# A change to a kernel

A Trainium2 kernel in Tile for eight cores. Each change is traced through the code before it is run; then its result is given, and at the end why.

## The inputs

From the reference program:

~~~python
D_MODEL = 1024
BATCH = 1
SEQ = 2048
DEPTH = 1
D_MIX = D_MODEL
D_CONV = D_MIX // 2
CONV_HEADS = 8
CONV_WIDTH = 3
D_POOL = D_MIX - D_CONV
POOL_WINDOWS = (2, 4, 8, 16)
N_POOL_GROUPS = len(POOL_WINDOWS)
D_POOL_GROUP = D_POOL // N_POOL_GROUPS
D_IN_PROJ = 3 * D_CONV + D_POOL
N_EXPERT_GROUPS = 4
EXPERTS_PER_GROUP = 8
N_EXPERTS = N_EXPERT_GROUPS * EXPERTS_PER_GROUP
TOP_K = 2
D_EXPERT = D_MODEL // 2
EXPERT_BLOCK = 128
D_PLE = 256
DEEPNORM_ALPHA = (2 * DEPTH) ** 0.25
DEEPNORM_BETA = (8 * DEPTH) ** -0.25
LN_EPS = 1e-5
kernel_name = "hybrid_conv_pool_hmoe_encoder"
_drawn_inputs = setup_float32
def setup_float32(seed: int = 0) -> dict:
    key = jax.random.key(0)
    ks = jax.random.split(key, 32)
    L, D = DEPTH, D_MODEL
    def nrm(k, shape, scale):
        return jax.random.normal(k, shape, jnp.float32) * scale
    return {
        "x": nrm(ks[0], (BATCH, SEQ, D), 1.0),
        "p": nrm(ks[1], (DEPTH, BATCH, SEQ, D_PLE), 1.0),
        "ln0_g": 1.0 + nrm(ks[2], (D,), 0.02),
        "ln0_b": nrm(ks[3], (D,), 0.02),
        "w_in": nrm(ks[4], (L, D, D_IN_PROJ), D ** -0.5),
        "b_in": nrm(ks[5], (L, D_IN_PROJ), 0.02),
        "conv_w": nrm(ks[6], (L, CONV_WIDTH, D_CONV), CONV_WIDTH ** -0.5),
        "pool_w": nrm(ks[7], (L, N_POOL_GROUPS, D_POOL_GROUP, D_POOL_GROUP), D_POOL_GROUP ** -0.5),
        "pool_scale": 1.0 + nrm(ks[8], (L, D_POOL), 0.02),
        "w_o": nrm(ks[9], (L, D_MIX, D), DEEPNORM_BETA * D_MIX ** -0.5),
        "ln1_g": 1.0 + nrm(ks[10], (L, D), 0.02),
        "ln1_b": nrm(ks[11], (L, D), 0.02),
        "w_router_group": nrm(ks[12], (L, D, N_EXPERT_GROUPS), D ** -0.5),
        "b_router_group": nrm(ks[13], (L, N_EXPERT_GROUPS), 0.01),
        "w_router_expert": nrm(ks[14], (L, N_EXPERT_GROUPS, D, EXPERTS_PER_GROUP), D ** -0.5),
        "b_router_expert": nrm(ks[15], (L, N_EXPERT_GROUPS, EXPERTS_PER_GROUP), 0.01),
        "w1": nrm(ks[16], (L, N_EXPERTS, D, D_EXPERT), D ** -0.5),
        "w3": nrm(ks[17], (L, N_EXPERTS, D, D_EXPERT), D ** -0.5),
        "w2": nrm(ks[18], (L, N_EXPERTS, D_EXPERT, D), DEEPNORM_BETA * D_EXPERT ** -0.5),
        "w_ple_gate": nrm(ks[19], (L, D, D), D ** -0.5),
        "b_ple_gate": nrm(ks[20], (L, D), 0.02),
        "w_ple_proj": nrm(ks[21], (L, D_PLE, D), DEEPNORM_BETA * D_PLE ** -0.5),
        "ln2_g": 1.0 + nrm(ks[22], (L, D), 0.02),
        "ln2_b": nrm(ks[23], (L, D), 0.02),
    }
def setup_float32(seed=0):
    import zlib
    import numpy as np
    out = dict(_drawn_inputs(seed))
    spreads = {}
    factors = {'b_in': 14.907,
     'pool_scale': 16.711,
     'b_router_group': 26.774,
     'b_router_expert': 21.541,
     'b_ple_gate': 29.364,
     'ln2_g': 22.755,
     'ln2_b': 23.357,
     'ln0_b': 4.147}
    for name, (base, spread) in spreads.items():
        noise = np.random.default_rng([zlib.crc32(name.encode()), seed]).standard_normal(out[name].shape)
        drawn = base * np.exp(spread * noise) if base else spread * noise
        out[name] = __import__('jax').numpy.asarray(drawn.astype(out[name].dtype))
    for name, factor in factors.items():
        out[name] = (out[name] * factor).astype(out[name].dtype)
    return out
def setup_inputs():
    return {k: jnp.asarray(v).astype(jnp.bfloat16) for k, v in setup_float32(0).items()}
~~~

## The kernel

This version passes the check below. Parts that the changes do not touch are left out, as marked.

~~~python
import numpy as np
import concourse.bass as bass
import concourse.tile as tile
from concourse import mybir
from concourse.libnrt import PhysicalAddress
from concourse.replica_groups import get_dma_mask_from_physical, logical_to_physical_core_id
from concourse.kernels.custom_comms.mesh import tile_mesh_allgather_device, tile_mesh_alltoall_device
F32 = mybir.dt.float32
BF = mybir.dt.bfloat16
I32 = mybir.dt.int32
U32 = mybir.dt.uint32
F16 = mybir.dt.float16
OP = mybir.AluOpType
ACT = mybir.ActivationFunctionType
AX = mybir.AxisListType
ALPHA = float(2 ** 0.25)
EPS = 1e-5
RG = [list(range(8))]
WINDOWS = (2, 4, 8, 16)
def input_shard_spec():
    return {"p": (None, None, ("core_a", "core_b", "hbm"), None)}
def _tables():
# ... lines 23 to 25 left out
    off = 0
    def put(name, a):
        nonlocal off
        a = np.asarray(a, np.float32)
        parts.append(a)
        cols[name] = (off, off + a.shape[1])
        off += a.shape[1]
# ... lines 33 to 52 left out
    return np.concatenate(parts, axis=1).astype(np.float32), cols, core, sel
def kernel(tc, ins, outs):
    nc = tc.nc
    V, S, G, T = nc.vector, nc.scalar, nc.gpsimd, nc.tensor
# ... lines 57 to 64 left out
    with es:
        cp = es.enter_context(tc.tile_pool(name="const", bufs=1))
        wp = es.enter_context(tc.tile_pool(name="wts", bufs=13))
        xr = es.enter_context(tc.tile_pool(name="xr", bufs=1))
        sb = es.enter_context(tc.tile_pool(name="sb", bufs=2))
        sm = es.enter_context(tc.tile_pool(name="small", bufs=2))
        dp = es.enter_context(tc.tile_pool(name="dram", bufs=1, space=bass.MemoryType.DRAM))
        pp = es.enter_context(tc.tile_pool(name="psum", bufs=6, space=bass.MemoryType.PSUM))
        pc = es.enter_context(tc.tile_pool(name="psumc", bufs=2, space=bass.MemoryType.PSUM))
        chain = ("fp_", "tp1", "lg", "mt", "mp", "rk", "ip", "tpp")
        def bank(shape, dt, name):
            return (pc if name in chain else pp).tile(shape, dt, name=name, tag="b")
        x = ins["x"]
        xt = [cp.tile([128, 1024], BF, name=f"x{h}", tag="xs", bufs=2) for h in range(2)]
        xh = sb.tile([128, 1024], BF, name="xh", tag="t2", bufs=3)
        ct = cp.tile([128, tab.shape[1]], F32, name="ct")
        x0d = nc.sync.dma_start(out=xt[0][:], in_=x[0, bass.ds(pid * 256, 128), :])
        nc.scalar.dma_start(out=xh[0:8, :], in_=x[0, bass.ds((pid * 256 + 2040) % 2048, 8), :])
        nc.scalar.dma_start(out=xh[8:16, :], in_=x[0, bass.ds((pid * 256 + 256) % 2048, 8), :])
        x1d = nc.sync.dma_start(out=xt[1][:], in_=x[0, bass.ds(pid * 256 + 128, 128), :])
        nc.sync.dma_start(out=ct[:], in_=tab_d[:, :])
        def C(name):
            a, b = cols[name]
            return ct[:, a:b]
        stg = cp.tile([48, 128], BF, name="stg")
        r0 = 0
        for src in (ins["ln0_g"][:], ins["ln0_b"][:], ins["b_in"][0, :], ins["pool_scale"][0, :]):
# ... lines 92 to 95 left out
        fv = cp.tile([128, 48], F32, name="fv")
        g0T, b0T, binT, pscT = fv[:, 0:8], fv[:, 8:16], fv[:, 16:32], fv[:, 32:36]
        cwf = fv[:, 36:48].rearrange("p (j c) -> p j c", c=4)
        def rowvec(name, src, n=1024, eng=G, **kw):
            t_ = cp.tile([128, n], BF, name=name, **kw)
            eng.dma_start(out=t_[:], in_=src.unsqueeze(0).broadcast_to([128, n]))
            return t_
        paced = [x0d, x1d]
        def after(i, j, why):
            tc.add_manual_dep(i.ins, j.ins.name, mybir.DependencyInfo(mybir.DependencyClass.Sync, mybir.DependencyReason.DATA), reason=why)
        def behind(i, j):
            tc.add_manual_dep(i.ins, j.ins.name, mybir.DependencyInfo(mybir.DependencyClass.NoSync, mybir.DependencyReason.DATA), reason="order")
        gate = []
        def w_dma(dst, src):
            nk = src.shape[1]
            for q in range(2):
                ks = slice(q * nk // 2, (q + 1) * nk // 2)
                i = nc.sync.dma_start(out=dst[:, ks, :], in_=src[:, ks, :])
                if gate:
                    after(i, gate.pop(), "gate weights")
                if len(paced) >= 3:
                    after(i, paced[-3], "pace weights")
                paced.append(i)
        def load_w(src, name):
            t_ = wp.tile([128, 4096], BF, name=name, tag="w")
            w_dma(t_[:].rearrange("p (a n) -> p a n", n=src.shape[-1]), src)
            return t_
        win = {}
        for u in (3, 0, 2, 1):
            win[u] = load_w(ins["w_in"][0, :, u * 512:(u + 1) * 512].rearrange("(k p) n -> p k n", p=128), f"win{u}")
        crt = cp.tile([128, 66], F32, name="crt")
        G.dma_start(out=crt[:], in_=core_d[bass.ds(pid, 1), :].broadcast_to([128, 66]))
        pw = cp.tile([128, 4, 128], BF, name="pw")
        G.dma_start(out=pw[:], in_=ins["pool_w"][0].rearrange("g c d -> c g d"))
        wo = [load_w(ins["w_o"][0, u * 512:(u + 1) * 512, :].rearrange("(k p) n -> p k n", p=128), f"wo{u}") for u in range(2)]
        g0R = rowvec("g0R", ins["ln0_g"][:], tag="gb", bufs=2)
        b0R = rowvec("b0R", ins["ln0_b"][:], tag="gb", bufs=2)
        g1R = rowvec("g1R", ins["ln1_g"][0, :], eng=nc.sync)
        b1R = rowvec("b1R", ins["ln1_b"][0, :], eng=nc.sync)
        wrb = cp.tile([128, 8, 36], BF, name="wrb")
# ... lines 136 to 138 left out
        wr = cp.tile([128, 8, 36], F32, name="wr")
        G.tensor_copy(out=wr[:], in_=wrb[:])
        brb = cp.tile([128, 36], BF, name="brb")
        nc.sync.dma_start(out=brb[:, 0:4], in_=ins["b_router_group"][0:1, :].broadcast_to([128, 4]))
        nc.sync.dma_start(out=brb[:, 4:36], in_=ins["b_router_expert"][0].rearrange("g e -> (g e)").unsqueeze(0).broadcast_to([128, 32]))
        br = cp.tile([128, 36], F32, name="br")
        G.tensor_copy(out=br[:], in_=brb[:])
        bgr = cp.tile([1, 1024], BF, name="bgr")
        nc.sync.dma_start(out=bgr[:], in_=ins["b_ple_gate"][0:1, :])
        wpg = [load_w(ins["w_ple_gate"][0, u * 512:(u + 1) * 512, :].rearrange("(k p) n -> p k n", p=128), f"wpg{u}") for u in range(2)]
        wppt = wp.tile([128, 4096], BF, name="wpp", tag="w")
        wpp = wppt[:, 0:2048].rearrange("p (k n) -> p k n", n=1024)
        w_dma(wpp, ins["w_ple_proj"][0].rearrange("(k p) n -> p k n", p=128))
        pt = cp.tile([128, 2, 256], BF, name="pt")
        nc.sync.dma_start(out=pt[:], in_=ins["p"][0, 0].rearrange("(h p) c -> p h c", p=128))
        self_ = cp.tile([32, 4], F32, name="self")
        G.dma_start(out=self_[:], in_=sel_d[bass.ds(pid, 1), :, :].rearrange("o e g -> (o e) g"))
        selb = cp.tile([32, 4], BF, name="selb")
        G.tensor_copy(out=selb[:], in_=self_[:])
        XD = [dp.tile([1024, 1024], BF, name=f"X{h}") for h in range(2)]
        ew = {}
        et = {}
        def load_e(g, j):
            e = pid + g * 8
            src = ins[("w1", "w3", "w2")[j]][0, bass.ds(e, 1), :, :].rearrange("o (k p) n -> p (o k) n", p=128)
            et[g, j] = load_w(src, f"e{g}{j}")
            ew[g, j] = et[g, j][:].rearrange("p (k n) -> p k n", n=(512, 512, 1024)[j])
        for g, j in ((0, 0), (0, 1), (0, 2), (1, 0)):
            load_e(g, j)
        identb = cp.tile([128, 128], BF, name="identb")
        S.copy(out=identb[:], in_=C("ident"))
        ltrib = cp.tile([128, 128], BF, name="ltrib")
        G.tensor_copy(out=ltrib[:], in_=C("ltri"))
        onesb = cp.tile([128, 128], BF, name="onesb")
        G.memset(onesb[:], 1.0)
        def ln_mv(src, mv, n=128):
            st = sm.tile([128, 2, 6], F32, name="st")
            for i in range(2):
                V.bn_stats(out=st[:n, i, :], in_=src[:n, i * 512:(i + 1) * 512])
            V.bn_aggr(out=mv, in_=st[:n, :, :])
        def rsqrt(var, n):
            ve = sm.tile([128, 2, n], F32, name="ve")
            V.tensor_scalar(out=ve[:, 0, :], in0=var, scalar1=EPS, scalar2=None, op0=OP.add)
            it = sm.tile([128, n], I32, name="it")
            V.tensor_scalar(out=it[:], in0=ve[:, 0, :].bitcast(I32), scalar1=1, scalar2=None, op0=OP.logical_shift_right)
            rs = sm.tile([128, n], F32, name="rs")
            V.tensor_scalar(out=rs[:].bitcast(I32), in0=it[:], scalar1=-1.0, scalar2=float(0x5F1FFFF9), op0=OP.mult, op1=OP.add)
            V.tensor_scalar(out=ve[:, 1, :], in0=ve[:, 0, :], scalar1=-0.703952253, scalar2=None, op0=OP.mult)
            V.tensor_scalar(out=ve[:, 0, :], in0=ve[:, 0, :], scalar1=-0.5, scalar2=None, op0=OP.mult)
            nt = sm.tile([128, n], F32, name="nt")
            for j, c in ((1, 0.703952253 * 2.38924456), (0, 1.5)):
                if n == 1:
                    V.tensor_scalar(out=nt[:], in0=rs[:], scalar1=rs[:, 0:1], scalar2=ve[:, j, 0:1], op0=OP.mult, op1=OP.mult)
                else:
                    V.tensor_tensor(out=nt[:], in0=rs[:], in1=rs[:], op=OP.mult)
                    V.tensor_tensor(out=nt[:], in0=nt[:], in1=ve[:, j, :], op=OP.mult)
                V.scalar_tensor_tensor(out=rs[:], in0=nt[:], scalar=c, in1=rs[:], op0=OP.add, op1=OP.mult)
            return rs
        x0Tt = xr.tile([128, 4096], BF, name="x0T", tag="sB")
        x0T = x0Tt[:, 0:2176].rearrange("p (k n) -> p k n", n=272)
        mv3 = cp.tile([128, 3, 2], F32, name="mv3")
        V.memset(mv3[:], 1.0)
        for i, (src, n) in enumerate(((xt[0], 128), (xh, 16), (xt[1], 128))):
            ln_mv(src, mv3[:n, i, :], n)
        rs3 = rsqrt(mv3[:, :, 1], 3)
        fp_ = bank([128, 48], BF, "fp_")
        T.transpose(fp_[:], stg[:], identb[:48, :48])
        V.tensor_copy(out=fv[:], in_=fp_[:])
        nb = sm.tile([128, 1], F32, name="nb")
        V.scalar_tensor_tensor(out=nb[:], in0=mv3[:, 2, 0:1], scalar=-1.0, in1=rs3[:, 2:3], op0=OP.mult, op1=OP.mult)
        for i, (src, n) in enumerate(((xt[0], 128), (xh, 16), (xt[1], 128))):
            xn = sb.tile([128, 1024], BF, name="xn", tag="t2", bufs=3)
# ... lines 211 to 232 left out
        def resid(h):
            i = 2 * h
            a = cp.tile([128, 1024], F32, name=f"ax0_{h}")
            i_ = V.scalar_tensor_tensor(out=a[:], in0=xt[h][:], scalar=mv3[:, i, 0:1], in1=g0R[:], op0=OP.subtract, op1=OP.mult)
            behind(i_, last_ev)
            V.scalar_tensor_tensor(out=a[:], in0=a[:], scalar=rs3[:, i:i + 1], in1=b0R[:], op0=OP.mult, op1=OP.add)
            ax0.append(a)
        yTt = xr.tile([128, 4096], BF, name="yT", tag="sA")
        yT = yTt[:, 0:2048].rearrange("p (h k n) -> p h k n", h=2, k=8)
        def zmm(dst, u, c, xs):
            w = win[u][:].rearrange("p (k n) -> p k n", n=512)
            for k in range(8):
                T.matmul(dst, lhsT=w[:, k, c * 128:(c + 1) * 128], rhs=xs[:, k, :], start=(k == 0), stop=(k == 7))
        def mixer(h):
            xs = x0T[:, :, h * 128:h * 128 + 144]
            msk = crt[:, 64 + h:65 + h]
            e0 = 0 if h == 0 else 136
            u4 = sb.tile([128, 4, 144], F32, name="u4", bufs=1)
            for q in range(2):
                up = bank([128, 2, 144], F32, "up")
                for c in range(2):
                    zmm(up[:, c, :], 3, 2 * q + c, xs)
                for c in range(2):
                    S.activation(out=u4[:, 2 * q + c, :], in_=up[:, c, :], func=ACT.Identity, bias=binT[:, 12 + 2 * q + c:13 + 2 * q + c], scale=1.0)
            V.tensor_scalar(out=u4[:, :, e0:e0 + 8], in0=u4[:, :, e0:e0 + 8], scalar1=msk, scalar2=None, op0=OP.mult)
            hh = sb.tile([128, 4, 144], F32, name="hh", bufs=1)
            v = sb.tile([128, 4, 144], F32, name="v", bufs=1)
            y = sb.tile([128, 4, 128], F32, name="y", bufs=1)
            for c in range(4):
                    p_ = bank([128, 3, 144], F32, "pz")
                    for j, u in ((0, 0), (1, 2), (2, 1)):
                        zmm(p_[:, j, :], u, c, xs)
                    S.activation(out=hh[:, c, :], in_=p_[:, 0, :], func=ACT.Identity, bias=binT[:, c:c + 1], scale=1.0)
                    V.scalar_tensor_tensor(out=v[:, c, :], in0=p_[:, 1, :], scalar=binT[:, 8 + c:9 + c], in1=hh[:, c, :], op0=OP.add, op1=OP.mult)
                    V.tensor_scalar(out=v[:, c, e0:e0 + 8], in0=v[:, c, e0:e0 + 8], scalar1=msk, scalar2=None, op0=OP.mult)
                    S.activation(out=y[:, c, :], in_=v[:, c, 7:135], func=ACT.Copy, scale=cwf[:, 0, c:c + 1])
                    V.scalar_tensor_tensor(out=y[:, c, :], in0=v[:, c, 8:136], scalar=cwf[:, 1, c:c + 1], in1=y[:, c, :], op0=OP.mult, op1=OP.add)
                    V.scalar_tensor_tensor(out=y[:, c, :], in0=v[:, c, 9:137], scalar=cwf[:, 2, c:c + 1], in1=y[:, c, :], op0=OP.mult, op1=OP.add)
                    V.scalar_tensor_tensor(out=yT[:, h, c, :], in0=p_[:, 2, 8:136], scalar=binT[:, 4 + c:5 + c], in1=y[:, c, :], op0=OP.add, op1=OP.mult)
            cur, n = u4, 144
            pd = sb.tile([128, 4, 128], BF, name="pd", bufs=1)
            zp = bank([128, 4, 128], F32, "zp")
            te = 0 if h == 0 else 120
            for c, w in enumerate(WINDOWS):
                st_ = w // 2
                n2 = n - st_
                nx = sb.tile([128, 4 - c, n2], F32, name=f"s{w}", bufs=1)
                src = cur[:, :, :] if c == 0 else cur[:, 1:, :]
                V.tensor_tensor(out=nx[:], in0=src[:, :, :n2], in1=src[:, :, st_:st_ + n2], op=OP.add)
                cur, n = nx, n2
                of = 8 - w // 2
                er = crt[:, h * 32 + c * 8:h * 32 + c * 8 + 8]
                V.tensor_tensor(out=nx[:, 0, of + te:of + te + 8], in0=nx[:, 0, of + te:of + te + 8], in1=er, op=OP.mult)
                V.scalar_tensor_tensor(out=pd[:, c, :], in0=nx[:, 0, of:of + 128], scalar=1.0 / w, in1=u4[:, c, 8:136], op0=OP.mult, op1=OP.subtract)
                T.matmul(zp[:, c, :], lhsT=pw[:, c, :], rhs=pd[:, c, :], start=True, stop=True)
            V.tensor_tensor(out=yT[:, h, 4:8, :], in0=zp[:], in1=pscT.unsqueeze(2).broadcast_to([128, 4, 128]), op=OP.mult)
        def route(h):
            mp = bank([128, 8, 4], F32, "mp")
            for r in range(8):
                T.matmul(mp[:, r, :], lhsT=mall[h][:, r, :], rhs=selb[:], start=True, stop=True)
            M = sm.tile([128, 32], F32, name="M")
            V.tensor_copy(out=M[:].rearrange("p (g r) -> p r g", g=4), in_=mp[:])
            Mb = sm.tile([128, 32], BF, name="Mb")
            V.tensor_copy(out=Mb[:], in_=M[:])
            inc = sm.tile([128, 32], F32, name="inc")
            V.tensor_tensor_scan(out=inc[:], data0=C("rmask"), data1=M[:], initial=0.0, op0=OP.mult, op1=OP.add)
            exc = sm.tile([128, 32], BF, name="exc")
            V.tensor_tensor(out=exc[:], in0=inc[:], in1=M[:], op=OP.subtract)
            rk = bank([128, 32], F32, "rk")
            T.matmul(rk[:], lhsT=ltrib[:], rhs=Mb[:], start=True, stop=False)
            T.matmul(rk[:], lhsT=onesb[:], rhs=exc[:], start=False, stop=True)
            mr = sm.tile([128, 32], F32, name="mr")
            V.tensor_tensor(out=mr[:], in0=M[:], in1=rk[:], op=OP.mult)
            rv = sm.tile([128, 8], F32, name="rv")
            V.tensor_reduce(out=rv[:], in_=mr[:].rearrange("p (g r) -> p r g", g=4), axis=AX.X, op=OP.add)
            B = sm.tile([128, 8, 4], F16, name="B")
            V.tensor_tensor(out=B[:], in0=M[:].rearrange("p (g r) -> p r g", g=4), in1=C("vals").unsqueeze(2).broadcast_to([128, 8, 4]), op=OP.mult)
            A = sb.tile([128, 8, 128], F16, name="A", tag="ad", bufs=1)
            V.tensor_tensor(out=A[:], in0=rv[:].unsqueeze(2).broadcast_to([128, 8, 128]), in1=C("iota").unsqueeze(1).broadcast_to([128, 8, 128]), op=OP.is_equal)
            ip = bank([128, 4], F32, "ip")
            for r in range(8):
                T.matmul(ip[:], lhsT=A[:, r, :], rhs=B[:, r, :], start=(r == 0), stop=(r == 7))
            idx = cp.tile([128, 4], I32, name=f"idx{h}")
            V.tensor_scalar(out=idx[:], in0=ip[:], scalar1=-1.0, scalar2=None, op0=OP.add)
            xgt = xr.tile([128, 4096], BF, name=f"xg{h}", tag=("sA", "sB")[h])
            xgt_.append(xgt)
            xg = xgt[:, 0:4096].rearrange("p (g n) -> p g n", n=1024)
            G.memset(xg, 0.0)
            for g in range(4):
                gi_ = G.indirect_dma_start(out=xg[:, g, :], out_offset=None, in_=XD[h][:, :], in_offset=bass.IndirectOffsetOnAxis(ap=idx[:, g:g + 1].bitcast(U32), axis=0), bounds_check=1023, oob_is_err=False)
                if h == 0 and g == 0:
                    gate.append(gi_)
            return xg, idx
        def up_phase(h, g):
            xg, idx = routed[h]
            w1, w3 = ew[g, 0], ew[g, 1]
            xT = sb.tile([128, 8, 128], BF, name="xT", tag="t2", bufs=3)
            for q in range(2):
                xp = bank([128, 4, 128], BF, "xp")
                for k in range(4):
                    T.transpose(xp[:, k, :], xg[:, g, (4 * q + k) * 128:(4 * q + k + 1) * 128], identb[:])
                if q == 0:
                    S.copy(out=xT[:, 0:4, :], in_=xp[:])
                else:
                    V.tensor_copy(out=xT[:, 4:8, :], in_=xp[:])
            hp = [bank([128, 4, 128], F32, "hp") for _ in range(2)]
            for j, w in ((0, w1), (1, w3)):
                for m in range(4):
                    for k in range(8):
                        T.matmul(hp[j][:, m, :], lhsT=w[:, k, m * 128:(m + 1) * 128], rhs=xT[:, k, :], start=(k == 0), stop=(k == 7))
            sl = sb.tile([128, 512], F32, name="sl", tag="sl")
            S.activation(out=sl[:], in_=hp[0][:].rearrange("p m n -> p (m n)"), func=ACT.Silu)
            hT = sb.tile([128, 4, 128], BF, name="hT")
            V.tensor_tensor(out=hT[:].rearrange("p m n -> p (m n)"), in0=sl[:], in1=hp[1][:].rearrange("p m n -> p (m n)"), op=OP.mult)
            return hT
        def down_phase(h, g, hT):
            xg, idx = routed[h]
            w2 = ew[g, 2]
            ys = sb.tile([128, 1024], BF, name="ys", tag="ys", bufs=3)
            for n in range(2):
                yp = bank([128, 512], F32, "yp")
                for m in range(4):
                    T.matmul(yp[:], lhsT=hT[:, m, :], rhs=w2[:, m, n * 512:(n + 1) * 512], start=(m == 0), stop=(m == 3))
                if n == 0:
                    S.copy(out=ys[:, 0:512], in_=yp[:])
                else:
                    V.tensor_copy(out=ys[:, 512:1024], in_=yp[:])
            G.indirect_dma_start(out=XD[h][:, :], out_offset=bass.IndirectOffsetOnAxis(ap=idx[:, g:g + 1].bitcast(U32), axis=0), in_=ys[:], in_offset=None, bounds_check=1023, oob_is_err=False)
        def ple(h):
            for n in range(2):
                ns = slice(n * 512, (n + 1) * 512)
                gt = bank([128, 512], F32, "gt")
                pj = bank([128, 512], F32, "pj")
                for k in range(8):
                    w = wpg[k // 4][:].rearrange("p (k n) -> p k n", n=1024)
                    T.matmul(gt[:], lhsT=x1Tb[h][:, k, :], rhs=w[:, k % 4, ns], start=(k == 0), stop=False)
                T.matmul(gt[:], lhsT=onesb[0:1, :], rhs=bgr[0:1, ns], start=False, stop=True)
                for k in range(2):
                    T.matmul(pj[:], lhsT=pT[:, k, h * 128:(h + 1) * 128], rhs=wpp[:, k, ns], start=(k == 0), stop=(k == 1))
                sg = sb.tile([128, 512], F32, name="sg", tag="sl")
                S.activation(out=sg[:], in_=gt[:], func=ACT.Tanh, scale=0.5)
                G.tensor_scalar(out=sg[:], in0=sg[:], scalar1=0.5, scalar2=0.5, op0=OP.mult, op1=OP.add)
                V.tensor_tensor(out=sg[:], in0=sg[:], in1=pj[:], op=OP.mult)
                V.scalar_tensor_tensor(out=base[h][:, ns], in0=base[h][:, ns], scalar=ALPHA, in1=sg[:], op0=OP.mult, op1=OP.add)
        def ship_back(h):
            rc = spare[h]
            with tc.collective(replica_groups=RG, shared_outs=rc, sems=2, stream=f"r{h}") as cc:
                for n in range(2):
                    inc = cc.remote_dma_broadcast_einops(rc[n], XD[h][:, n * 512:(n + 1) * 512], remote_sem=cc.sems[n], rearrange="R (S t) f -> S t R f", sizes={"t": 128})
                    cc.wait_inc(cc.sems[n], inc, acquire=[rc[n]])
            return rc
        def combine(h, rc):
            dg = sb.tile([128, 8, 128], BF, name="dg", tag="ad", bufs=1)
            for c in range(8):
                V.tensor_scalar(out=dg[:, c, :], in0=identb[:], scalar1=gate8[h][:, c:c + 1], scalar2=None, op0=OP.mult)
            t2 = base[h]
            st = sm.tile([128, 2, 6], F32, name="st")
            for n in range(2):
                ns = slice(n * 512, (n + 1) * 512)
                fp = bank([128, 512], F32, "fp")
                for c in range(8):
                    i_ = T.matmul(fp[:], lhsT=dg[:, c, :], rhs=rc[n][:, c, :], start=(c == 0), stop=(c == 7))
                if h == 1:
                    stores[0](n, i_)
                V.tensor_tensor(out=t2[:, ns], in0=t2[:, ns], in1=fp[:], op=OP.add)
                V.bn_stats(out=st[:, n, :], in_=t2[:, ns])
            mv = sm.tile([128, 2], F32, name="mv")
            V.bn_aggr(out=mv[:], in_=st[:])
            rs = rsqrt(mv[:, 1:2], 1)
            ot = sb.tile([128, 1024], BF, name="ot", tag="ys", bufs=3)
            oa = spare[2 + h]
            with tc.collective(replica_groups=RG, shared_outs=oa, sems=2, stream=f"o{h}") as cc:
                for n in range(2):
                    ns = slice(n * 512, (n + 1) * 512)
                    V.scalar_tensor_tensor(out=t2[:, ns], in0=t2[:, ns], scalar=mv[:, 0:1], in1=g2R[:, ns], op0=OP.subtract, op1=OP.mult)
                    V.scalar_tensor_tensor(out=ot[:, ns], in0=t2[:, ns], scalar=rs[:, 0:1], in1=b2R[:, ns], op0=OP.mult, op1=OP.add)
                for arm in tc.SwitchCoreId([mybir.EngineType.Pool]):
                    r = arm.logical % 8
                    t = logical_to_physical_core_id(arm.logical - r, arm.node_id_4)
                    to = PhysicalAddress.from_phys(t)
                    for n in range(2):
                        cc.remote_dma(oa[n][:, r, :], ot[:, n * 512:(n + 1) * 512], remote_sem=cc.sems[n], pid=to.pnc, routing_id=to.rid, dma_engine_mask=get_dma_mask_from_physical(arm.pa.phys, t))
                    if r == 0:
                        total = sum(get_dma_mask_from_physical(logical_to_physical_core_id(arm.logical + q, arm.node_id_4), t).bit_count() for q in range(8))
                        for n in range(2):
                            cc.wait_inc(cc.sems[n], total, acquire=[oa[n]])
            def store(n, dep=None):
                i = nc.sync.dma_start(out=out[0].rearrange("(r b t) f -> t r b f", r=8, b=2)[:, :, h, n * 512:(n + 1) * 512], in_=oa[n])
                if dep is not None:
                    after(i, dep, "store behind the exchange")
            if h == 0:
                stores.append(store)
            else:
                for n in range(2):
                    store(n)
# ... lines 428 to 430 left out
        routed = []
# ... lines 432 to 434 left out
        for h in range(2):
            mixer(h)
            resid(h)
            if h == 0:
                pT = cp.tile([128, 2, 256], BF, name="pT")
                for hh_ in range(2):
                    tp = bank([128, 2, 128], BF, "tpe")
                    for k in range(2):
                        T.transpose(tp[:, k, :], pt[:, hh_, k * 128:(k + 1) * 128], identb[:])
                    S.copy(out=pT[:, :, hh_ * 128:(hh_ + 1) * 128], in_=tp[:])
            if h == 1:
                routed.append(route(0))
                for g, j in ((2, 1), (2, 2), (3, 0), (3, 1), (3, 2)):
                    load_e(g, j)
                g2R = rowvec("g2R", ins["ln2_g"][0, :], eng=nc.sync)
                b2R = rowvec("b2R", ins["ln2_b"][0, :], eng=nc.sync)
            t1 = ax0[h]
            for n in range(2):
                mx = bank([128, 512], F32, "mx")
                for k in range(8):
                    w = wo[k // 4][:].rearrange("p (k n) -> p k n", n=1024)
                    T.matmul(mx[:], lhsT=yT[:, h, k, :], rhs=w[:, k % 4, n * 512:(n + 1) * 512], start=(k == 0), stop=(k == 7))
                V.scalar_tensor_tensor(out=t1[:, n * 512:(n + 1) * 512], in0=ax0[h][:, n * 512:(n + 1) * 512], scalar=ALPHA, in1=mx[:], op0=OP.mult, op1=OP.add)
            mv = sm.tile([128, 2], F32, name="mv")
            ln_mv(t1, mv[:])
# ... lines 460 to 463 left out
            sd = cp.tile([128, 1024], BF, name=f"send{h}", tag="xs", bufs=2)
            sdi = S.copy(out=sd[:], in_=x1[:])
            tile_mesh_allgather_device(tc, XD[h][:, :].rearrange("(r p) f -> r p f", p=128), sd[:], "R p f -> S R p f", replica_groups=RG, stream=f"x{h}")
            if h == 0:
                gate.append(sdi)
                for g, j in ((1, 1), (1, 2), (2, 0)):
                    load_e(g, j)
            base.append(x1)
            x1f = sb.tile([128, 8, 128], F32, name="x1f", tag="f4", bufs=1)
            xb = cp.tile([128, 8, 128], BF, name=f"x1T{h}")
            for q in range(2):
                tp = bank([128, 4, 128], F32, "tp1")
                for k in range(4):
                    T.transpose(tp[:, k, :], x1[:, (4 * q + k) * 128:(4 * q + k + 1) * 128], C("ident"))
                if q == 0:
                    S.copy(out=x1f[:, 0:4, :], in_=tp[:])
                    S.copy(out=xb[:, 0:4, :], in_=tp[:])
                else:
# ... lines 482 to 486 left out
            L = sm.tile([128, 44], F32, name="L")
            V.memset(L[:, 36:44], -1e30)
            V.tensor_tensor(out=L[:, 0:36], in0=lg[:], in1=br[:], op=OP.add)
            gp = sm.tile([128, 8], F32, name="gp")
            V.memset(gp[:, 4:8], -1e30)
            V.tensor_copy(out=gp[:, 0:4], in_=L[:, 0:4])
            g8 = sm.tile([128, 8], F32, name="g8")
            V.max(out=g8[:], in_=gp[:])
            gi = sm.tile([128, 8], U32, name="gi")
            V.max_index(out=gi[:], in_max=g8[:], in_values=gp[:])
            gif = sm.tile([128, 1], F32, name="gif")
            V.tensor_copy(out=gif[:], in_=gi[:, 0:1])
            th = sm.tile([128, 4], F32, name="th")
            V.tensor_scalar(out=th[:], in0=L[:, 0:4], scalar1=g8[:, 0:1], scalar2=0.5, op0=OP.subtract, op1=OP.mult)
            S.activation(out=th[:], in_=th[:], func=ACT.Tanh)
            den = sm.tile([128, 4], F32, name="den")
# ... lines 503 to 505 left out
            gw = sm.tile([128, 1], F32, name="gw")
            V.tensor_reduce(out=gw[:], in_=den[:], axis=AX.X, op=OP.add)
            V.reciprocal(out=gw[:], in_=gw[:])
            pen = sm.tile([128, 4], F32, name="pen")
            V.tensor_scalar(out=pen[:], in0=C("iota")[:, 0:4], scalar1=gif[:, 0:1], scalar2=None, op0=OP.is_equal)
            V.tensor_scalar(out=pen[:], in0=pen[:], scalar1=1e30, scalar2=-1e30, op0=OP.mult, op1=OP.add)
            me = sm.tile([128, 32], F32, name="me")
            V.tensor_tensor(out=me[:].rearrange("p (g e) -> p g e", e=8), in0=L[:, 4:36].rearrange("p (g e) -> p g e", e=8), in1=pen[:].unsqueeze(2).broadcast_to([128, 4, 8]), op=OP.add)
            e8 = sm.tile([128, 8], F32, name="e8")
            V.max(out=e8[:], in_=me[:])
            ei = sm.tile([128, 8], U32, name="ei")
            V.max_index(out=ei[:], in_max=e8[:], in_values=me[:])
            eif = sm.tile([128, 2], F32, name="eif")
            V.tensor_copy(out=eif[:], in_=ei[:, 0:2])
            oh = sm.tile([128, 2, 32], F32, name="oh")
            for j in range(2):
                V.tensor_scalar(out=oh[:, j, :], in0=C("iota")[:, 0:32], scalar1=eif[:, j:j + 1], scalar2=None, op0=OP.is_equal)
            msk = sm.tile([128, 32], BF, name="msk")
# ... lines 524 to 526 left out
            ms = cp.tile([32, 128], BF, name=f"ms{h}")
            V.tensor_copy(out=ms[:], in_=mt[:])
            ma = cp.tile([32, 8, 128], BF, name=f"mall{h}")
# ... lines 530 to 532 left out
            dd = sm.tile([128, 1], F32, name="dd")
            V.tensor_tensor(out=dd[:], in0=e8[:, 0:1], in1=e8[:, 1:2], op=OP.subtract)
            S.activation(out=dd[:], in_=dd[:], func=ACT.Tanh, scale=0.5)
            ww = sm.tile([128, 2], F32, name="ww")
# ... lines 537 to 539 left out
            gg = sm.tile([128, 32], F32, name="gg")
            V.tensor_scalar(out=gg[:], in0=oh[:, 0, :], scalar1=ww[:, 0:1], scalar2=None, op0=OP.mult)
            V.scalar_tensor_tensor(out=gg[:], in0=oh[:, 1, :], scalar=ww[:, 1:2], in1=gg[:], op0=OP.mult, op1=OP.add)
            g8c = cp.tile([128, 8], F32, name=f"g8c{h}")
            V.tensor_reduce(out=g8c[:], in_=gg[:].rearrange("p (g c) -> p c g", c=8), axis=AX.X, op=OP.add)
            gate8.append(g8c)
        ple(0)
        ple(1)
        routed.append(route(1))
        spare = [[t_[:].rearrange("p (r f) -> p r f", f=512) for t_ in q] for q in
                 ((wppt, xgt_[0]), (et[1, 0], et[1, 1]), (et[0, 0], et[0, 1]), (et[1, 2], et[2, 0]))]
        pend = None
        rcs = {}
        for h, g in [(h, g) for h in range(2) for g in range(4)]:
            hT = up_phase(h, g)
            if pend:
                down_phase(*pend)
                if pend[:2] == (0, 3):
                    rcs[0] = ship_back(0)
                if pend[:2] == (1, 0):
                    combine(0, rcs[0])
            pend = (h, g, hT)
        down_phase(*pend)
        combine(1, ship_back(1))
~~~

## The check

Each version is built for the chip and then run in the instruction-level simulator with its race detector on. The run must end, and the outputs must be finite and agree with the reference within bounds. A version can fail by a data race, a semaphore race, a deadlock, NaN or inf, wrong values, a read of memory that it has not written, or a refusal by the build. The simulator fills memory that was never written with NaN and refuses most reads of bytes that still belong to an earlier tile. Tile gives a tile its slot at its first write; tiles of one tag take their slots in the order in which the code first writes them, while other ready work may be reordered; a deadlock over slots is found when the kernel is built.

## Change 1, to the kernel above

~~~diff
--- before.py
+++ after.py
@@ -71,7 +71,7 @@
         dp = es.enter_context(tc.tile_pool(name="dram", bufs=1, space=bass.MemoryType.DRAM))
         pp = es.enter_context(tc.tile_pool(name="psum", bufs=6, space=bass.MemoryType.PSUM))
         pc = es.enter_context(tc.tile_pool(name="psumc", bufs=2, space=bass.MemoryType.PSUM))
-        chain = ("fp_", "tp1", "lg", "mt", "mp", "rk", "ip", "tpp")
+        chain = ("fp_", "tp1", "lg", "mt", "mp", "rk", "ip", "ipo")
         def bank(shape, dt, name):
             return (pc if name in chain else pp).tile(shape, dt, name=name, tag="b")
         x = ins["x"]
@@ -123,6 +123,8 @@
         win = {}
         for u in (3, 0, 2, 1):
             win[u] = load_w(ins["w_in"][0, :, u * 512:(u + 1) * 512].rearrange("(k p) n -> p k n", p=128), f"win{u}")
+        pt = cp.tile([128, 2, 256], BF, name="pt")
+        nc.sync.dma_start(out=pt[:], in_=ins["p"][0, 0].rearrange("(h p) c -> p h c", p=128))
         crt = cp.tile([128, 66], F32, name="crt")
         G.dma_start(out=crt[:], in_=core_d[bass.ds(pid, 1), :].broadcast_to([128, 66]))
         pw = cp.tile([128, 4, 128], BF, name="pw")
@@ -149,8 +151,6 @@
         wppt = wp.tile([128, 4096], BF, name="wpp", tag="w")
         wpp = wppt[:, 0:2048].rearrange("p (k n) -> p k n", n=1024)
         w_dma(wpp, ins["w_ple_proj"][0].rearrange("(k p) n -> p k n", p=128))
-        pt = cp.tile([128, 2, 256], BF, name="pt")
-        nc.sync.dma_start(out=pt[:], in_=ins["p"][0, 0].rearrange("(h p) c -> p h c", p=128))
         self_ = cp.tile([32, 4], F32, name="self")
         G.dma_start(out=self_[:], in_=sel_d[bass.ds(pid, 1), :, :].rearrange("o e g -> (o e) g"))
         selb = cp.tile([32, 4], BF, name="selb")
@@ -171,6 +171,8 @@
         G.tensor_copy(out=ltrib[:], in_=C("ltri"))
         onesb = cp.tile([128, 128], BF, name="onesb")
         G.memset(onesb[:], 1.0)
+        onesf = cp.tile([128, 4], F32, name="onesf")
+        G.memset(onesf[:], 1.0)
         def ln_mv(src, mv, n=128):
             st = sm.tile([128, 2, 6], F32, name="st")
             for i in range(2):
@@ -247,7 +249,9 @@
             xs = x0T[:, :, h * 128:h * 128 + 144]
             msk = crt[:, 64 + h:65 + h]
             e0 = 0 if h == 0 else 136
-            u4 = sb.tile([128, 4, 144], F32, name="u4", bufs=1)
+            ra = sb.tile([128, 2304], BF, name="ra", tag="xT")[:].bitcast(F32)
+            rb = sb.tile([128, 2304], BF, name="rb", tag="xT")[:].bitcast(F32)
+            u4 = ra[:, 0:576].rearrange("p (c n) -> p c n", n=144)
             for q in range(2):
                 up = bank([128, 2, 144], F32, "up")
                 for c in range(2):
@@ -255,9 +259,9 @@
                 for c in range(2):
                     S.activation(out=u4[:, 2 * q + c, :], in_=up[:, c, :], func=ACT.Identity, bias=binT[:, 12 + 2 * q + c:13 + 2 * q + c], scale=1.0)
             V.tensor_scalar(out=u4[:, :, e0:e0 + 8], in0=u4[:, :, e0:e0 + 8], scalar1=msk, scalar2=None, op0=OP.mult)
-            hh = sb.tile([128, 4, 144], F32, name="hh", bufs=1)
-            v = sb.tile([128, 4, 144], F32, name="v", bufs=1)
-            y = sb.tile([128, 4, 128], F32, name="y", bufs=1)
+            hh = ra[:, 576:1152].rearrange("p (c n) -> p c n", n=144)
+            v = rb[:, 0:576].rearrange("p (c n) -> p c n", n=144)
+            y = rb[:, 576:1088].rearrange("p (c n) -> p c n", n=128)
             for c in range(4):
                     p_ = bank([128, 3, 144], F32, "pz")
                     for j, u in ((0, 0), (1, 2), (2, 1)):
@@ -273,10 +277,11 @@
             pd = sb.tile([128, 4, 128], BF, name="pd", bufs=1)
             zp = bank([128, 4, 128], F32, "zp")
             te = 0 if h == 0 else 120
+            rc_ = sb.tile([128, 1024], F32, name="rc", tag="f4", bufs=1)
             for c, w in enumerate(WINDOWS):
                 st_ = w // 2
                 n2 = n - st_
-                nx = sb.tile([128, 4 - c, n2], F32, name=f"s{w}", bufs=1)
+                nx = (rc_[:, 0:4 * n2] if c == 0 else rc_[:, 572:572 + 3 * n2]).rearrange("p (c n) -> p c n", n=n2) if c < 2 else sb.tile([128, 4 - c, n2], F32, name=f"s{w}", bufs=1)
                 src = cur[:, :, :] if c == 0 else cur[:, 1:, :]
                 V.tensor_tensor(out=nx[:], in0=src[:, :, :n2], in1=src[:, :, st_:st_ + n2], op=OP.add)
                 cur, n = nx, n2
@@ -298,22 +303,62 @@
             V.tensor_tensor_scan(out=inc[:], data0=C("rmask"), data1=M[:], initial=0.0, op0=OP.mult, op1=OP.add)
             exc = sm.tile([128, 32], BF, name="exc")
             V.tensor_tensor(out=exc[:], in0=inc[:], in1=M[:], op=OP.subtract)
-            rk = bank([128, 32], F32, "rk")
-            T.matmul(rk[:], lhsT=ltrib[:], rhs=Mb[:], start=True, stop=False)
-            T.matmul(rk[:], lhsT=onesb[:], rhs=exc[:], start=False, stop=True)
+            rkt = bank([128, 2, 32], F32, "rk")
+            rk = rkt[:, 0, :]
+            T.matmul(rkt[:, 1, :], lhsT=onesb[:], rhs=Mb[:], start=True, stop=True)
+            T.matmul(rk, lhsT=ltrib[:], rhs=Mb[:], start=True, stop=False)
+            T.matmul(rk, lhsT=onesb[:], rhs=exc[:], start=False, stop=True)
             mr = sm.tile([128, 32], F32, name="mr")
-            V.tensor_tensor(out=mr[:], in0=M[:], in1=rk[:], op=OP.mult)
+            V.tensor_tensor(out=mr[:], in0=M[:], in1=rk, op=OP.mult)
             rv = sm.tile([128, 8], F32, name="rv")
             V.tensor_reduce(out=rv[:], in_=mr[:].rearrange("p (g r) -> p r g", g=4), axis=AX.X, op=OP.add)
             B = sm.tile([128, 8, 4], F16, name="B")
             V.tensor_tensor(out=B[:], in0=M[:].rearrange("p (g r) -> p r g", g=4), in1=C("vals").unsqueeze(2).broadcast_to([128, 8, 4]), op=OP.mult)
-            A = sb.tile([128, 8, 128], F16, name="A", tag="ad", bufs=1)
+            A = sb.tile([128, 8, 128], F16, name="A", tag="ad", bufs=2)
             V.tensor_tensor(out=A[:], in0=rv[:].unsqueeze(2).broadcast_to([128, 8, 128]), in1=C("iota").unsqueeze(1).broadcast_to([128, 8, 128]), op=OP.is_equal)
             ip = bank([128, 4], F32, "ip")
             for r in range(8):
                 T.matmul(ip[:], lhsT=A[:, r, :], rhs=B[:, r, :], start=(r == 0), stop=(r == 7))
             idx = cp.tile([128, 4], I32, name=f"idx{h}")
             V.tensor_scalar(out=idx[:], in0=ip[:], scalar1=-1.0, scalar2=None, op0=OP.add)
+            n4 = sm.tile([128, 4], F32, name="n4")
+            V.tensor_reduce(out=n4[:], in_=rkt[:, 1, :].rearrange("p (g r) -> p g r", g=4), axis=AX.X, op=OP.add)
+            o4 = sm.tile([128, 4], F32, name="o4")
+            V.tensor_scalar(out=o4[:], in0=n4[:], scalar1=-128.0, scalar2=0.0, op0=OP.add, op1=OP.max)
+            oc = sm.tile([128, 4], F32, name="oc")
+            V.tensor_tensor_scan(out=oc[:], data0=onesf[:], data1=o4[:], initial=0.0, op0=OP.mult, op1=OP.add)
+            os_ = sm.tile([128, 4], F32, name="os")
+            V.scalar_tensor_tensor(out=os_[:], in0=oc[:], scalar=-128.0, in1=o4[:], op0=OP.add, op1=OP.subtract)
+            mo = sm.tile([128, 32], F32, name="mo")
+            V.tensor_tensor(out=mo[:].rearrange("p (g r) -> p g r", g=4), in0=rk.rearrange("p (g r) -> p g r", g=4), in1=os_[:].unsqueeze(2).broadcast_to([128, 4, 8]), op=OP.add)
+            V.tensor_tensor(out=mo[:], in0=mo[:], in1=M[:], op=OP.mult)
+            ro = sm.tile([128, 8], F32, name="ro")
+            V.tensor_reduce(out=ro[:], in_=mo[:].rearrange("p (g r) -> p r g", g=4), axis=AX.X, op=OP.add)
+            BO = sm.tile([128, 8, 5], F16, name="BO")
+            V.scalar_tensor_tensor(out=BO[:, :, 0:4], in0=mr[:].rearrange("p (g r) -> p r g", g=4), scalar=128.0, in1=B[:], op0=OP.is_ge, op1=OP.mult)
+            bs = sm.tile([128, 8], F32, name="bs")
+            V.tensor_reduce(out=bs[:], in_=BO[:, :, 0:4], axis=AX.X, op=OP.add)
+            V.tensor_copy(out=BO[:, :, 4], in_=bs[:])
+            AO = sb.tile([128, 8, 128], F16, name="AO", tag="ad", bufs=2)
+            V.tensor_tensor(out=AO[:], in0=ro[:].unsqueeze(2).broadcast_to([128, 8, 128]), in1=C("iota").unsqueeze(1).broadcast_to([128, 8, 128]), op=OP.is_equal)
+            ipo = bank([128, 5], F32, "ipo")
+            for r in range(8):
+                T.matmul(ipo[:], lhsT=AO[:, r, :], rhs=BO[:, r, :], start=(r == 0), stop=(r == 7))
+            idxo = cp.tile([128, 5], I32, name=f"idxo{h}")
+            V.tensor_scalar(out=idxo[:], in0=ipo[:], scalar1=-1.0, scalar2=None, op0=OP.add)
+            fl = sm.tile([128, 4], F32, name="fl")
+            V.tensor_scalar(out=fl[:], in0=o4[:], scalar1=1.0, scalar2=None, op0=OP.min)
+            wd = sm.tile([128, 8], F32, name="wd")
+            V.tensor_scalar(out=wd[:, 0:4], in0=fl[:], scalar1=oc[:, 3:4], scalar2=128.0, op0=OP.mult, op1=OP.min)
+            V.tensor_scalar(out=wd[:, 4:8], in0=fl[:], scalar1=510.0, scalar2=2.0, op0=OP.mult, op1=OP.add)
+            V.tensor_scalar(out=n4[:], in0=n4[:], scalar1=128.0, scalar2=2.0, op0=OP.min, op1=OP.max)
+            V.tensor_tensor(out=wd[:, 0:4], in0=wd[:, 0:4], in1=n4[:], op=OP.add)
+            wi = cp.tile([128, 8], I32, name=f"wi{h}")
+            V.tensor_copy(out=wi[:], in_=wd[:])
+            ms_ = []
+            for q in range(2):
+                rg = [T.value_load(wi[0:1, 4 * q + g:4 * q + g + 1], min_val=1, max_val=(256, 512)[q]) for g in range(4)]
+                ms_.append(T.move_shape([T.shape_register(h * 8 + q * 4 + g) for g in range(4)], [[(1, r_)] for r_ in rg]))
             xgt = xr.tile([128, 4096], BF, name=f"xg{h}", tag=("sA", "sB")[h])
             xgt_.append(xgt)
             xg = xgt[:, 0:4096].rearrange("p (g n) -> p g n", n=1024)
@@ -322,42 +367,65 @@
                 gi_ = G.indirect_dma_start(out=xg[:, g, :], out_offset=None, in_=XD[h][:, :], in_offset=bass.IndirectOffsetOnAxis(ap=idx[:, g:g + 1].bitcast(U32), axis=0), bounds_check=1023, oob_is_err=False)
                 if h == 0 and g == 0:
                     gate.append(gi_)
-            return xg, idx
-        def up_phase(h, g):
-            xg, idx = routed[h]
-            w1, w3 = ew[g, 0], ew[g, 1]
-            xT = sb.tile([128, 8, 128], BF, name="xT", tag="t2", bufs=3)
+            xgo = sb.tile([128, 1024], BF, name="xgo", tag="t2", bufs=3)
+            G.memset(xgo[:], 0.0)
+            G.indirect_dma_start(out=xgo[:], out_offset=None, in_=XD[h][:, :], in_offset=bass.IndirectOffsetOnAxis(ap=idxo[:, 4:5].bitcast(U32), axis=0), bounds_check=1023, oob_is_err=False)
+            return xg, idx, idxo, xgo, ms_
+        def dyn(h, q, g, dst, w, mv, **kw):
+            if kw["start"]:
+                T.matmul(dst, lhsT=w, rhs=mv, **kw)
+                return
+            sr = T.shape_register(h * 8 + q * 4 + g)
+            i = T.matmul(dst.shape_from_register(sr), lhsT=w, rhs=mv.shape_from_register(sr), **kw)
+            behind(i, routed[h][4][q])
+        def turn(src, dst):
             for q in range(2):
                 xp = bank([128, 4, 128], BF, "xp")
                 for k in range(4):
-                    T.transpose(xp[:, k, :], xg[:, g, (4 * q + k) * 128:(4 * q + k + 1) * 128], identb[:])
+                    T.transpose(xp[:, k, :], src[:, (4 * q + k) * 128:(4 * q + k + 1) * 128], identb[:])
                 if q == 0:
-                    S.copy(out=xT[:, 0:4, :], in_=xp[:])
+                    S.copy(out=dst[:, 0:4, :], in_=xp[:])
                 else:
-                    V.tensor_copy(out=xT[:, 4:8, :], in_=xp[:])
-            hp = [bank([128, 4, 128], F32, "hp") for _ in range(2)]
-            for j, w in ((0, w1), (1, w3)):
-                for m in range(4):
-                    for k in range(8):
-                        T.matmul(hp[j][:, m, :], lhsT=w[:, k, m * 128:(m + 1) * 128], rhs=xT[:, k, :], start=(k == 0), stop=(k == 7))
-            sl = sb.tile([128, 512], F32, name="sl", tag="sl")
-            S.activation(out=sl[:], in_=hp[0][:].rearrange("p m n -> p (m n)"), func=ACT.Silu)
-            hT = sb.tile([128, 4, 128], BF, name="hT")
-            V.tensor_tensor(out=hT[:].rearrange("p m n -> p (m n)"), in0=sl[:], in1=hp[1][:].rearrange("p m n -> p (m n)"), op=OP.mult)
+                    V.tensor_copy(out=dst[:, 4:8, :], in_=xp[:])
+        def turn_shared(h):
+            xTo = sb.tile([128, 1024], BF, name="xTo", tag="t2", bufs=3)
+            turn(routed[h][3], xTo[:].rearrange("p (k n) -> p k n", n=128))
+            return xTo[:].rearrange("p (k n) -> p k n", n=128)
+        def up_phase(h, g):
+            xg = routed[h][0]
+            w1, w3 = ew[g, 0], ew[g, 1]
+            xT = sb.tile([128, 2304], BF, name="xT", tag="xT")[:, 0:2048].rearrange("p (k n) -> p k n", n=256)
+            turn(xg[:, g, :], xT[:, :, 0:128])
+            S.copy(out=xT[:, :, 128:256], in_=shared[h])
+            hT = sb.tile([128, 4, 256], BF, name="hT")
+            for q in range(2):
+                hp = [bank([128, 2, 256], F32, "hp") for _ in range(2)]
+                for j, w in ((0, w1), (1, w3)):
+                    for m in range(2):
+                        for k in range(8):
+                            dyn(h, 0, g, hp[j][:, m, :], w[:, k, (2 * q + m) * 128:(2 * q + m + 1) * 128], xT[:, k, :], start=(k == 0), stop=(k == 7))
+                sl = sb.tile([128, 512], F32, name="sl", tag="sl")
+                S.activation(out=sl[:], in_=hp[0][:].rearrange("p m n -> p (m n)"), func=ACT.Silu)
+                V.tensor_tensor(out=hT[:, 2 * q:2 * q + 2, :].rearrange("p m n -> p (m n)"), in0=sl[:], in1=hp[1][:].rearrange("p m n -> p (m n)"), op=OP.mult)
             return hT
         def down_phase(h, g, hT):
-            xg, idx = routed[h]
+            xg, idx, idxo = routed[h][:3]
             w2 = ew[g, 2]
-            ys = sb.tile([128, 1024], BF, name="ys", tag="ys", bufs=3)
-            for n in range(2):
-                yp = bank([128, 512], F32, "yp")
-                for m in range(4):
-                    T.matmul(yp[:], lhsT=hT[:, m, :], rhs=w2[:, m, n * 512:(n + 1) * 512], start=(m == 0), stop=(m == 3))
-                if n == 0:
-                    S.copy(out=ys[:, 0:512], in_=yp[:])
-                else:
-                    V.tensor_copy(out=ys[:, 512:1024], in_=yp[:])
-            G.indirect_dma_start(out=XD[h][:, :], out_offset=bass.IndirectOffsetOnAxis(ap=idx[:, g:g + 1].bitcast(U32), axis=0), in_=ys[:], in_offset=None, bounds_check=1023, oob_is_err=False)
+            for b in range(2):
+                ys = sb.tile([128, 1024], BF, name="ys", tag="ys", bufs=4)
+                for n in range(2):
+                    yp = bank([128, 512], F32, "yp")
+                    for m in range(4):
+                        if b == 0:
+                            T.matmul(yp[:], lhsT=hT[:, m, 0:128], rhs=w2[:, m, n * 512:(n + 1) * 512], start=(m == 0), stop=(m == 3))
+                        else:
+                            dyn(h, 1, g, yp[:], hT[:, m, 128:256], w2[:, m, n * 512:(n + 1) * 512], start=(m == 0), stop=(m == 3))
+                    if n + b == 1:
+                        V.tensor_copy(out=ys[:, n * 512:(n + 1) * 512], in_=yp[:])
+                    else:
+                        S.copy(out=ys[:, n * 512:(n + 1) * 512], in_=yp[:])
+                ix = idx if b == 0 else idxo
+                G.indirect_dma_start(out=XD[h][:, :], out_offset=bass.IndirectOffsetOnAxis(ap=ix[:, g:g + 1].bitcast(U32), axis=0), in_=ys[:], in_offset=None, bounds_check=1023, oob_is_err=False)
         def ple(h):
             for n in range(2):
                 ns = slice(n * 512, (n + 1) * 512)
@@ -382,7 +450,7 @@
                     cc.wait_inc(cc.sems[n], inc, acquire=[rc[n]])
             return rc
         def combine(h, rc):
-            dg = sb.tile([128, 8, 128], BF, name="dg", tag="ad", bufs=1)
+            dg = sb.tile([128, 8, 128], BF, name="dg", tag="ad", bufs=2)
             for c in range(8):
                 V.tensor_scalar(out=dg[:, c, :], in0=identb[:], scalar1=gate8[h][:, c:c + 1], scalar2=None, op0=OP.mult)
             t2 = base[h]
@@ -399,7 +467,7 @@
             mv = sm.tile([128, 2], F32, name="mv")
             V.bn_aggr(out=mv[:], in_=st[:])
             rs = rsqrt(mv[:, 1:2], 1)
-            ot = sb.tile([128, 1024], BF, name="ot", tag="ys", bufs=3)
+            ot = sb.tile([128, 1024], BF, name="ot", tag="ys", bufs=4)
             oa = spare[2 + h]
             with tc.collective(replica_groups=RG, shared_outs=oa, sems=2, stream=f"o{h}") as cc:
                 for n in range(2):
@@ -446,8 +514,8 @@
                 routed.append(route(0))
                 for g, j in ((2, 1), (2, 2), (3, 0), (3, 1), (3, 2)):
                     load_e(g, j)
-                g2R = rowvec("g2R", ins["ln2_g"][0, :], eng=nc.sync)
-                b2R = rowvec("b2R", ins["ln2_b"][0, :], eng=nc.sync)
+                g2R = rowvec("g2R", ins["ln2_g"][0, :], eng=nc.sync, tag="gb", bufs=2)
+                b2R = rowvec("b2R", ins["ln2_b"][0, :], eng=nc.sync, tag="gb", bufs=2)
             t1 = ax0[h]
             for n in range(2):
                 mx = bank([128, 512], F32, "mx")
@@ -469,7 +537,7 @@
                 for g, j in ((1, 1), (1, 2), (2, 0)):
                     load_e(g, j)
             base.append(x1)
-            x1f = sb.tile([128, 8, 128], F32, name="x1f", tag="f4", bufs=1)
+            x1f = sb.tile([128, 1024], F32, name="x1f", tag="f4", bufs=1)[:].rearrange("p (k n) -> p k n", n=128)
             xb = cp.tile([128, 8, 128], BF, name=f"x1T{h}")
             for q in range(2):
                 tp = bank([128, 4, 128], F32, "tp1")
@@ -548,9 +616,12 @@
         routed.append(route(1))
         spare = [[t_[:].rearrange("p (r f) -> p r f", f=512) for t_ in q] for q in
                  ((wppt, xgt_[0]), (et[1, 0], et[1, 1]), (et[0, 0], et[0, 1]), (et[1, 2], et[2, 0]))]
+        shared = {}
         pend = None
         rcs = {}
         for h, g in [(h, g) for h in range(2) for g in range(4)]:
+            if g == 0:
+                shared[h] = turn_shared(h)
             hT = up_phase(h, g)
             if pend:
                 down_phase(*pend)
~~~

### Trace

1. Hunks in order.
 - `chain`: "tpp" out, "ipo" in (PSUM pool `pc`, 2 banks).
 - `pt`: its load moves earlier on the sync queue.
 - `onesf`: new F32 [128,4].
 - mixer: `u4`, `hh`, `v`, `y` become views of `ra`, `rb` (tag "xT", 2 slots of 4608 B). The first two window sums become views of `rc_` (tag "f4", 1 slot).
 - route: `rkt` [128,2,32], counts `n4`, overflow ranks, `AO`/`BO`, `ipo`, `idxo`, `wi`, shape registers 0..15, `xgo` (tag "t2"). "ad" goes to 2 slots.
 - expert phases: 256 columns, `dyn` matmuls, two scatters per group; "ys" goes to 4 slots.
 - `g2R`, `b2R` join tag "gb". `x1f` is reshaped. `shared` is filled at g == 0.

2. Mixer views. `ra` holds 2304/2 = 1152 F32: `u4` 0..575, `hh` 576..1151. `rb`: `v` 0..575, `y` 576..1087. No two views overlap. Does any read come before its write? `u4` is written for all four c by the two q trips. `hh[:, c, :]` and `v[:, c, :]` are written over 144 columns before `v[:, c, 7:135]` is read, and `y` is written by the Copy first. Every read finds its bytes.

3. Window sums. c=0: n2 = 143, so 4*143 = 572 floats at 0. c=1: n2 = 141, 3*141 = 423 floats, 572..994, inside 1024. c=1 reads the first region and writes the second; c=2 reads the second into its own tile `s8` (n2 = 137); c=3 gives 129. For c=3, `of` = 0 and `te` = 120 reach column 128 of 129. In bounds.

4. Slots of "f4" and "xT". First writes on "f4": `rc_` (0), `x1f` (0), `rc_` (1), `x1f` (1). Can the single slot make a cycle? `rc_`(0) is last read in mixer(0), before `x1f`(0) is made from x1. `x1f`(0) is consumed by the router block of h = 0, which needs nothing of mixer(1). On "xT": `ra`, `rb`, `ra`, `rb`, then the eight `xT`. `rb`'s last read makes `yT`, `ra`'s last read makes `pd`; neither needs a later tile. No cycle.

5. "gb": `g0R`, `b0R`, `g2R`, `b2R`. The second pair is written after `resid(1)` in code order, and resid(0) and resid(1) are the printed readers of the first pair. The sync queue holds at `g2R` until resid(1) has read. Does resid(1) need a later sync transfer? It takes `xt`, `mv3`, `rs3`, `g0R`, `b0R`, all loaded earlier, and `last_ev`, which precedes it. The wait ends.

6. "t2" in the printed code: `xh`, the `xn`, then `xgo`(0), `xgo`(1), `xTo`(0), `xTo`(1). `xTo`(1) may need `xgo`(0)'s slot, whose last reader is `turn_shared(0)`. Fine. "ad": `A`, `AO`, `A`, `AO`, `dg`, `dg`; each is dead after its eight matmuls.

7. Bank `rkt`. The count matmul starts and stops in columns 32..63, then `rk` starts in 0..31. Does the second start spoil the counts? The Trainium skill's PSUM page says first_mm clears bits over the bank and leaves unwritten data alone; no later matmul writes the count columns. The counts stay. `pc` order is `mp`, `rkt`, `ip`, `ipo`. `ipo` can take `rkt`'s bank after `mr`, `n4` and `mo` have read it; none of these depends on `ipo`, and `AO` depends on `mo` anyway.

8. Overflow arithmetic, taking counts (130, 90, 131, 70). `o4` = (2,0,3,0), `oc` = (2,2,5,5), `os_` = oc-128-o4 = (-128,-126,-126,-123). With zero-based ranks, group 0's ranks 128,129 give slots 0,1; group 2's 128..130 give 2..4. Could rank 127 of group 2 take slot 1? Its `mr` is below 128, so `BO` is 0 there and it adds nothing. `BO` holds values that `B` already held in F16; column 4 sums over g, where a token has at most one nonzero because `pen` admits one group. Empty slots give 0-1 = -1, out of bounds as U32 and skipped by `oob_is_err=False`. The contents of "ltri" and "vals" are left out; the passing `idx` rests on the same tables.

9. Widths. Group 0: fl = 1, wd = min(5,128)+128 = 133: columns 0..127 own, 128..132 shared. Group 1: 0+90. The second four are 512 or 2. Limits: 2..256 and 2..512, within `max_val`. Registers h*8+q*4+g run 0..15 without repeat.

10. `dyn`. k=0 is full width with start, so all 256 (or 512) columns are written and their bits set; k=1..7 add only over the register width. Do Silu, the products or the down stage read NaN? Columns beyond the width hold a finite first partial product. Their row indices in `idx` or `idxo` are -1, so the garbage is not scattered. For group 1, its shared columns are partial and its `idxo` column is all -1. Group 0 with overflow gets 512 columns. Correct rows are complete.

11. Register order. `value_load` on `wi` waits for VectorE as a tile read; `behind(i, routed[h][4][q])` keeps each narrowed matmul after its `move_shape`, both on TensorE. The bank `hp` [128,2,256] F32 is exactly 2 KiB; m=1 starts after m=0's group ended. How the builder treats the loaded values between load and move is not printed, and the Trainium skill does not say.

12. `xT`: columns 0..127 come from `turn`, 128..255 from `S.copy` of `shared[h]`. `shared[0]` is made at (0,0) and `shared[1]` at (1,0), before use. `xgo` is memset before a gather that may skip rows. `ys` is fully written by the two n trips.

13. DRAM. Both scatters write `XD[h]` after the five gathers in code order, and Tile orders accesses to that tile. Tokens of `idx` and `idxo` are disjoint: rank 128 and above matches no `iota` value in `A`. `ship_back(0)` follows down_phase(0,3), so both of its scatters. `spare[0]` reuses `xgt_[0]`, last read by up_phase(0,3), which comes earlier.

14. Legality. The new PSUM reads are on VectorE, one PSUM operand each. GpSimd touches only SBUF. Reductions write F32. Space: about 4 KiB each is saved by "gb" and by the two sums; `hT`, "ys" and "ad" add 2 KiB each; the mixer's 8960 B become 9216 B. Growth with the small tiles is nil or slightly negative.

15. Forecast: no certain fault is found. The riskiest new access is the register-shaped matmul, closed by the full-width `if kw["start"]` write and by `behind`. The remaining doubt is builder treatment of the shape registers. The version should pass.

Verdict before the run: it passes the check (chance of passing: 76 in 100).

### Result

The version passed the check.

## Why change 1 passed

A near version read memory that it had not written, or went out of bounds:

~~~text
concourse.bass_interp.WorkerFailure: Worker process crashed during simulation: 1 (exit code 1), 2 (exit code 1), 3 (exit code 1), 4 (exit code 1), 5 (exit code 1), 6 (exit code 1), 7 (exit code 1), 8 (exit code 1)
Worker 1 raised RuntimeError: Attempt to read data for psum tensor hp_1469 (id: 56) accessed memory that's potentially conflicting with
- gt_1246 (line 76, id: 46)
(The other workers' errors are in this exception's `raised`, and on stderr.)
~~~

From that version to this one:

~~~diff
--- before.py
+++ after.py
@@ -373,4 +373,7 @@
             return xg, idx, idxo, xgo, ms_
         def dyn(h, q, g, dst, w, mv, **kw):
+            if kw["start"]:
+                T.matmul(dst, lhsT=w, rhs=mv, **kw)
+                return
             sr = T.shape_register(h * 8 + q * 4 + g)
             i = T.matmul(dst.shape_from_register(sr), lhsT=w, rhs=mv.shape_from_register(sr), **kw)
~~~

The easiest place to break is the bank pair `hp`, `bank([128, 2, 256], F32, "hp")`. Matmuls with k = 1 to 7 write only a register-given width, yet `S.activation(out=sl[:], in_=hp[0][:]...)` and the product with `hp[1]` read all 256 columns of both halves. The line that keeps this right is `if kw["start"]:` with its plain `T.matmul(dst, lhsT=w, rhs=mv, **kw)`: at k = 0 every column of `dst` is written, so each half belongs to `hp` before the narrowed matmuls add to part of it, and the whole bank does before it is read.

The near version lacks exactly that branch, so all eight k steps were narrowed. Its message names the pair: a read of `hp_1469` meets bytes still belonging to `gt_1246`, the `ple` tile that held a bank of the same `pp` tag "b". Columns beyond the register width had never been written by `hp`. The deciding rule is the checker's, from the section "The check" and the message: most reads of bytes that still belong to an earlier tile are refused.

The same branch serves `yp` in the second half of `down_phase`, where a group without overflow gets width 2 of 512. The partial values past the width are finite, and their rows carry index -1, so `oob_is_err=False` drops them from the scatter.

On a chip. No chip run of this version is shown, and a pass in the simulator leaves that open.

The trace in hindsight. The forecast was right. Step 10 decided it: full-width k = 0, then narrowed accumulation, with the stray columns finite and unscattered; step 15 named that line as the riskiest access. Two statements are false. Step 6, "each is dead after its eight matmuls": each `dg` feeds sixteen, eight for each of the two n in `combine`; none of them waits for a later "ad" tile, so the conclusion stands. Step 14, "The new PSUM reads are on VectorE": ScalarE makes some too, with `S.activation` on the second `hp` pair and `S.copy` of `yp` at b = 1, n = 1; ScalarE may read PSUM, so the legality stands. The pass settles step 11's open doubt about registers for the build and the simulator only. Steps 5 and 8 leaned on left-out lines (`last_ev`, the tables).

To carry over. When matmuls are narrowed by a runtime shape while later instructions read the full PSUM tile, check that every column read has been written in that tile, here by full-width starting matmuls, and that the partial results beyond the width are discarded.
